# A change to a kernel

A Trainium2 kernel in Tile. Each change is traced through the code before it is run; then its result is given, and at the end why.

## The inputs

From the reference program:

~~~python
D_MODEL = 1024
BATCH = 1
SEQ = 256
DEPTH = 2
GRID_W = 64
CTX_LEN = 256
EPS = 1e-6
F32 = jnp.float32
MLA_HEADS = 8
MLA_NOPE = 64
MLA_ROPE = 32
MLA_V = 64
MLA_Q_LORA = 256
MLA_KV_LORA = 128
ROPE_NF = MLA_ROPE // 4
ROPE_BASE = 10000.0
Q_BLOCK = 128
HY_CH = 512
HY_ORDER = 2
HY_BANDS = 16
HY_EMB_DIM = 1 + 2 * HY_BANDS
HY_FILTER_WIDTH = 64
HY_SIN_FREQ = 1.0
HY_DECAY_TARGET = 1e-2
HY_FAST_DECAY = 0.3
HY_SLOW_DECAY = 1.5
HY_MIN_DECAY = math.log(HY_DECAY_TARGET) / HY_SLOW_DECAY
HY_MAX_DECAY = math.log(HY_DECAY_TARGET) / HY_FAST_DECAY
AB_IN = MLA_Q_LORA + MLA_KV_LORA + MLA_ROPE + (HY_ORDER + 1) * HY_CH
AB_OUT = MLA_HEADS * MLA_V + HY_CH
HG_EXPAND = 128
HG_HEADS = D_MODEL // HG_EXPAND
HG_WIDTH = HG_HEADS * HG_EXPAND
HG_CHUNK = 64
FFN_HIDDEN = 2816
N_EVEN = (DEPTH + 1) // 2
N_ODD = DEPTH // 2
kernel_name = 'hybrid_mla_hyena_hgrn2_prefix_dit'
~~~

The reference program's inputs, by name, type and shape:

~~~text
x: float32 [1, 256, 1024]
c: float32 [1, 1024]
ctx: float32 [1, 256, 1024]
c_ctx: float32 [1024]
mod_w: float32 [2, 1024, 6144]
mod_b: float32 [2, 6144]
norm1_g: float32 [2, 1024]
norm2_g: float32 [2, 1024]
ffn_w_up: float32 [2, 1024, 5632]
ffn_conv_w: float32 [2, 3, 5632]
ffn_conv_b: float32 [2, 5632]
ffn_w_down: float32 [2, 2816, 1024]
ab_w_in: float32 [1, 1024, 1952]
mla_q_norm_g: float32 [1, 256]
mla_w_q_b: float32 [1, 256, 768]
mla_kv_norm_g: float32 [1, 128]
mla_w_kv_b: float32 [1, 128, 1024]
hy_conv_w: float32 [1, 3, 1536]
hy_conv_b: float32 [1, 1536]
hy_w1: float32 [1, 33, 64]
hy_b1: float32 [1, 64]
hy_w2: float32 [1, 64, 64]
hy_b2: float32 [1, 64]
hy_w3: float32 [1, 64, 2048]
hy_bias: float32 [1, 2, 512]
ab_w_out: float32 [1, 1024, 1024]
hg_w_in: float32 [1, 1024, 5120]
hg_lb_logits: float32 [2, 2, 1024]
hg_norm_g: float32 [1, 128]
hg_w_out: float32 [1, 1024, 1024]
final_norm_g: float32 [1024]
~~~

## The kernel

This version passes the check below. Parts that the changes do not touch are left out, as marked.

~~~python
import math
from contextlib import ExitStack, contextmanager
import numpy as np
import concourse.bass as bass
import concourse.tile as tile
from concourse import mybir
F32 = mybir.dt.float32
F32R = mybir.dt.float32r
U8 = mybir.dt.uint8
AF = mybir.ActivationFunctionType
ALU = mybir.AluOpType
AX = mybir.AxisListType
PSUM = bass.MemoryType.PSUM
D = 1024
SEQ = 256
HID = 2816
NHB = HID // 128
EPS = 1e-6
# ... lines 19 to 29 stand in the diff
    for par in range(2):
        ang = 2.0 * np.pi * np.outer(2 * tp + par, f) / 512.0
        mats += [np.cos(ang), np.sin(ang)]
    for par in range(2):
        ang = 2.0 * np.pi * np.outer(f, 2 * tp + par) / 512.0
        mats += [np.cos(ang) / 256.0, np.sin(ang) / 256.0]
    c["dft"] = np.stack(mats, axis=1).reshape(128, 8 * 128).astype(np.float32)
    order = np.concatenate([np.arange(0, 256, 2), np.arange(1, 256, 2)])
# ... lines 38 to 42 left out
    lo, hi = math.log(1e-2) / 1.5, math.log(1e-2) / 0.3
# ... lines 44 to 47 left out
    row = np.repeat(np.arange(rows), 64).astype(np.float32)
    col = np.tile(np.arange(64), rows).astype(np.float32)
# ... lines 50 to 54 left out
        for half in range(2):
# ... lines 56 to 70 left out
NC0 = 128
OFF = dict(zip([n for n, _ in COLS], np.cumsum([0] + [k for _, k in COLS]).tolist()))
def host(inputs):
# ... lines 74 to 76 left out
    src["cols0"], src["cols1"] = np.ascontiguousarray(cols[:, :NC0]), np.ascontiguousarray(cols[:, NC0:])
    hyp = np.zeros((64, 386), np.float32)
    hyp[:33, 0:256] = c.pop("zfeat")
    hyp[:33, 256:320] = inputs["hy_w1"][0]
    hyp[:, 320:384] = inputs["hy_w2"][0]
    hyp[:, 384] = inputs["hy_b1"][0]
    hyp[:, 385] = inputs["hy_b2"][0]
# ... lines 84 to 89 stand in the diff
        self.ctx = ctx
        P = lambda name, bufs, **k: ctx.enter_context(tc.tile_pool(name=name, bufs=bufs, **k))
        self.const = P("const", 1)
        self.wp = P("wp", 1)
        self.RB, self.HB = 2, 4
        self.modb = "sc"
    def pool(self, name, side="left"):
        return self.tc.tile_pool(name=name, bufs=1, side=side, reuse_waits="tile")
# ... lines 98 to 107 left out
    def bank(self, tag):
        return self.ps.tile([128, 512], F32, tag=tag, bufs=self.nbank[tag], name=tag)
    def mmps(self):
        return self.bank("mm")
    def tpps(self):
        return self.bank("tp")
# ... lines 114 to 122 stand in the diff
        k, n = v.shape[1], v.shape[2]
        hi = self.wp.tile([128, 1024], F32R, tag="hi", bufs=self.HB, name="hi")
        lo = self.wp.tile([128, 1024], F32R, tag="lo", bufs=self.HB, name="lo")
        hv = hi[:, : k * n].rearrange("p (k n) -> p k n", k=k)
        lv = lo[:, : k * n].rearrange("p (k n) -> p k n", k=k)
        nc.scalar.copy(hv, v)
        nc.vector.tensor_tensor(lv, v, hv.bitcast(F32), op=ALU.subtract)
        return hv, lv
    def mm3(self, ps, l, r, start, stop):
        mm = self.nc.tensor.matmul
        mm(ps, lhsT=l[0], rhs=r[0], start=start, stop=False)
        mm(ps, lhsT=l[0], rhs=r[1], start=False, stop=False)
        return mm(ps, lhsT=l[1], rhs=r[0], start=False, stop=stop)
# ... lines 136 to 141 left out
    def gemm_b(self, actf, kbs, tiles, W, wkb0, c0, n, evac, last=1, behind=()):
        acc = {t: self.mmps() for t in tiles}
# ... lines 144 to 147 left out
        for g in groups:
            parts = []
            with self.after(behind if g is not groups[0] else ()):
                for c, m in g:
                    raw = self.load_raw(W, wkb0 + c, m, c0, n)
# ... lines 153 to 155 left out
            for t in tiles:
                with self.after(behind if t >= 2 else ()):
                    for s, e, (h, l) in parts:
                        for k in range(e):
                            kk = s + k
                            self.mm3(acc[t][:, :n], actf(kbs[kk], t), (h[:, k, :], l[:, k, :]), kk == 0, kk == nk - 1)
        for t in tiles:
            evac(t, acc[t])
    def setup(self):
        nc, A, const = self.nc, self.A, self.const
        ncol = sum(k for _, k in COLS)
# ... lines 167 to 254 stand in the diff
        return ss
    def modulate(self, pool, xns, s, layer, which, kps=range(4)):
        nc = self.nc
        for kp in kps:
            tp = self.tpps()
            for b in range(2):
                for i in range(2):
                    k = 2 * kp + b
                    nc.tensor.transpose(tp[:, b * 256 + i * 128 : b * 256 + i * 128 + 128],
                                        xns[i][:, k * 128 : k * 128 + 128], self.ident)
            h = pool.tile([128, 2, 256], F32, tag="hm", bufs=2, name="hm")
            for b in range(2):
# ... lines 267 to 273 stand in the diff
            dve = nc.vector.tensor_tensor(lo, h, hi.bitcast(F32), op=ALU.subtract)
        self.anchors = [act.ins, dve.ins]
    @contextmanager
    def after(self, anchors):
        with ExitStack() as st:
            for a in anchors:
                st.enter_context(self.tc.issue_after(a))
            yield
# ... lines 282 to 285 left out
    def resid(self, pool, G, sss=None):
        nc = self.nc
        def mk(c):
            def evac(t, ps):
                tmp = pool.tile([128, 512], F32, tag="rtmp", bufs=2, name="rtmp")
# ... lines 291 to 297 left out
    def act_t(self, kb, t):
        return self.ah[:, kb, t * 128 : t * 128 + 128], self.al[:, kb, t * 128 : t * 128 + 128]
    def conv3(self, y, ps, nseq, w, b):
        nc = self.nc
        nc.scalar.activation(y, ps, AF.Identity, scale=w[1], bias=b)
        yv = y.rearrange("p (s t) -> p s t", s=nseq)
# ... lines 304 to 314 stand in the diff
        gl = gpool.tile([128, pmax, ntok], F32R, name="gl")
# ... lines 316 to 324 stand in the diff
                    for b in (b0, b0 + 1):
# ... lines 326 to 332 stand in the diff
                            for k in range(8):
                                self.mm3(ps[b, kind][:, c], (h[:, k, :], l[:, k, :]),
                                         (self.ah[:, k, c], self.al[:, k, c]), k == 0, k == 7)
                        if sp == spl - 1:
                            ys = []
                            for kind in range(2):
                                y = pool.tile([128, ntok], F32, tag=f"y{kind}", bufs=2, name="y")
# ... lines 340 to 344 left out
                            nc.gpsimd.tensor_tensor(ys[1], ys[0], ys[1], op=ALU.mult)
                            nc.scalar.copy(gh[:, b - p0, :], ys[1])
                            nc.vector.tensor_tensor(gl[:, b - p0, :], ys[1], gh[:, b - p0, :].bitcast(F32), op=ALU.subtract)
                if fillers:
                    fillers.pop(0)()
            gt = lambda kb, t: (gh[:, kb, t * 128 : t * 128 + 128], gl[:, kb, t * 128 : t * 128 + 128])
            mkres = self.resid(gpool, G, sss if p1 == NHB else None)
# ... lines 352 to 357 stand in the diff
        C1, C2, C3 = 6.28125, 0.0019350051879882812, 3.019916e-07
        MAGIC = 12582912.0
        a = pool.tile([64, n], F32, tag="sa", bufs=1, name="sa")
        k = pool.tile([64, n], F32, tag="sk", bufs=1, name="sk")
        nc.vector.tensor_scalar(a, ps, bias, None, op0=ALU.add)
        nc.vector.tensor_scalar(k, a, 1.0 / (2.0 * math.pi), MAGIC, op0=ALU.mult, op1=ALU.add)
        nc.vector.tensor_scalar(k, k, -MAGIC, None, op0=ALU.add)
        for c in (C1, C2, C3):
            nc.vector.scalar_tensor_tensor(a, k, -c, a, op0=ALU.mult, op1=ALU.add)
        nc.vector.tensor_scalar(a, a, 3.1415925, -3.1415925, op0=ALU.min, op1=ALU.max)
        nc.scalar.activation(out, a, AF.Sin)
# ... lines 369 to 387 stand in the diff
        self.win = tmp.tile([128, 2, 512], F32, name="win")
        nc.sync.dma_start(out=self.win.rearrange("p a b -> p (a b)"), in_=A["win"])
        self.dft = sp.tile([128, 8, 128], F32, name="dft")
        nc.sync.dma_start(out=self.dft.rearrange("p a b -> p (a b)"), in_=A["dft"])
        self.K = [None, None]
    def spec_order(self, o, kp, tmp):
        nc, A = self.nc, self.A
        a2, w3 = self.spec_in
        win = self.win
        self.K[o] = kp.tile([128, 4, 512], F32, name=f"kspec{o}")
        pm = []
        for par in range(2):
            hf = tmp.tile([128, 512], F32, tag="hf", bufs=1, name="hf")
            hb = tmp.tile([128, 512], F32, tag="hb", bufs=1, name="hb")
            for d, h in ((0, hf), (1, hb)):
                pp = self.mmps()
                nc.tensor.matmul(pp, lhsT=a2[:, par * 128 : par * 128 + 128],
# ... lines 405 to 414 stand in the diff
            nc.gpsimd.tensor_tensor(m, hf, hb, op=ALU.subtract)
            pm.append((p, m))
        for ri in range(2):
# ... lines 418 to 420 left out
            es = tmp.tile([128, 512], F32, tag="es", bufs=1, name="es")
# ... lines 422 to 424 left out
    def long_conv(self, pool, src, s, o, hf, evac):
        nc = self.nc
        tp = self.bank("cv")
# ... lines 428 to 442 left out
        K = self.K[o]
# ... lines 444 to 458 left out
        ps = self.bank("cv")
        pv = ps.rearrange("p (c r t) -> p c r t", c=2, r=2)
# ... lines 461 to 475 left out
    def tok(self, t):
        return slice(t * 128, t * 128 + 128)
    def mla_z(self, pool, behind):
        nc, A = self.nc, self.A
        zq = [None] * 4
        ss = pool.tile([128, 8], F32, name="mss")
        sq = pool.tile([128, 256], F32, name="msq")
# ... lines 483 to 491 left out
        nc, A = self.nc, self.A
        zq, ss = self.zq, self.mss
# ... lines 494 to 509 left out
        tp = self.tpps()
        for t in range(4):
            nc.tensor.transpose(tp[:96, self.tok(t)], zq[t][:, 320:416], self.ident)
        self.kt = [mp.tile([96, 512], F32, name=f"kt{i}") for i in range(3)]
# ... lines 514 to 529 left out
        nc, A = self.nc, self.A
        raw = pool.tile([128, 640], F32, tag="hraw", bufs=1, name="hraw")
# ... lines 532 to 537 left out
        nc.vector.tensor_tensor(l, raw, h.bitcast(F32), op=ALU.subtract)
        self.hw = (h, l)
    def mla_head(self, pool, h):
# ... lines 541 to 543 left out
        ps = self.bank("sc")
# ... lines 545 to 552 left out
        ps = self.bank("sc")
# ... lines 554 to 561 left out
        for t in range(4):
# ... lines 563 to 574 left out
            dst = (ptx if t < 2 else ptc)[:, :, (t % 2) * 128 : (t % 2) * 128 + 128]
            nc.vector.tensor_copy(dst, tp[:, :n].rearrange("p (j c) -> p j c", c=128))
        self.pt[h % 2] = (ptx, ptc)
    def mla_pv(self, b, direct):
        nc = self.nc
        po = self.bank("po")
# ... lines 581 to 592 left out
    def mla_out(self, b, src=None):
# ... lines 594 to 597 left out
    def hy_proj(self, vx, c, behind=()):
        nc, A = self.nc, self.A
        raw = self.load_raw(A["ab_w_in"][0], 0, 8, 416 + c * 256, 256)
# ... lines 601 to 614 left out
    def layer0(self):
        nc, A, tc = self.nc, self.A, self.tc
        with ExitStack() as lc:
            sp = lc.enter_context(self.pool("hysp"))
            vrx = ExitStack()
            with self.banks("start", mm=4, tp=2, sc=2):
                hctx, rctx = ExitStack(), ExitStack()
                k0 = rctx.enter_context(self.pool("k0", "right"))
                s2x = ExitStack()
# ... lines 624 to 647 stand in the diff
                second = self.anchors
# ... lines 649 to 656 stand in the diff
                vx = [vxp.tile([128, 4, 512], F32, tag=f"vx{i}", bufs=1, name=f"vx{i}") for i in range(2)]
                hp = hctx.enter_context(self.pool("hyc"))
                mctx = ExitStack()
                mp = mctx.enter_context(self.pool("mla"))
            with self.banks("attn", mm=2, sc=2, cv=2, tp=1, po=1):
# ... lines 662 to 669 stand in the diff
                def conv2(s, hf):
                    def ev(pv):
                        x2 = self.conv_dst(vx[2], s, hf)
                        nc.vector.tensor_tensor(x2, pv, x2, op=ALU.mult)
                    self.long_conv(hp, vx[1], s, 1, hf, ev)
                def hy(c):
                    if c == 4:
                        rctx.close()
                        vx.append(vxp.tile([128, 4, 512], F32, tag="vx0", bufs=1, name="vx2"))
                        self.modp, self.MB = vrx.enter_context(self.pool("modab", "right")), 2
                        self.modb = "mm"
                    self.hy_proj(vx, c)
# ... lines 682 to 693 stand in the diff
                        hi = self.ah[:, 4 + 2 * hf : 6 + 2 * hf, s * 256 : s * 256 + 256]
                        lo = self.al[:, 4 + 2 * hf : 6 + 2 * hf, s * 256 : s * 256 + 256]
                        nc.scalar.copy(hi, z)
                        nc.gpsimd.tensor_tensor(lo, z, hi.bitcast(F32), op=ALU.subtract)
                mctx.close()
                hctx.close()
            with self.banks("conv", mm=4, sc=2, tp=2), self.pool("abo") as hp, self.pool("g1") as g1p:
# ... lines 701 to 708 stand in the diff
                    for c in range(2):
                        self.gemm_half(kb0, A["ab_w_out"][0], c, mk(c))
        with self.banks("ffn0", mm=5, tp=2, sc=1):
            with self.pool("n2", "right") as np_:
                self.norm_mod(np_, sss, (0, 1), 0, 1)
# ... lines 714 to 725 stand in the diff
    def gemm_half(self, kb0, W, c, evac):
        raw = self.load_raw(W, kb0, 4, c * 512, 512)
        w = [self.split_w(raw[:, s : s + 2, :]) for s in (0, 2)]
# ... lines 729 to 739 left out
    def lower_bounds(self, pool):
        nc = self.nc
        lg = self.cv("hg_lb_logits", 0, 32).rearrange("p (d r) -> p d r", d=2)
        m = pool.tile([128, 16], F32, name="lbm")
        e = pool.tile([128, 2, 16], F32, name="lbe")
        self.lb = self.const.tile([128, 16], F32, name="lb")
        self.omlb = self.const.tile([128, 16], F32, name="omlb")
        nc.vector.tensor_tensor(m, lg[:, 0, :], lg[:, 1, :], op=ALU.max)
        for d in range(2):
            nc.vector.tensor_tensor(e[:, d, :], lg[:, d, :], m, op=ALU.subtract)
        nc.scalar.activation(e, e, AF.Exp)
        nc.vector.tensor_tensor(m, e[:, 0, :], e[:, 1, :], op=ALU.add)
        nc.vector.reciprocal(m, m)
        for d in range(2):
            nc.vector.tensor_tensor(e[:, d, :], e[:, d, :], m, op=ALU.mult)
        nc.vector.tensor_tensor(self.lb, e[:, 0, :], e[:, 1, :], op=ALU.add)
        nc.vector.tensor_tensor(self.lb, self.lb, e[:, 0, :], op=ALU.subtract)
        nc.vector.tensor_scalar(self.omlb, self.lb, -1.0, 1.0, op0=ALU.mult, op1=ALU.add)
    def gla_proj(self, pool, hp):
        nc, A = self.nc, self.A
        W = A["hg_w_in"][0]
        pq = self.mmps()
        raw = self.load_raw(W, 0, 8, hp * 256, 256)
# ... lines 763 to 772 left out
        K = pool.tile([128, 2, 2, 512], F32, tag="gK", bufs=2, name="gK")
# ... lines 774 to 788 left out
    def gla_chain(self, pool, q, F, K):
        nc = self.nc
        Q = pool.tile([128, 2, 2, 256], F32, tag="gQ", bufs=2, name="gQ")
# ... lines 792 to 816 left out
        for lv in range(8):
# ... lines 818 to 832 left out
            elif lv < 7:
                if lv == 5:
                    pa = self.bank("ga")
                    pv = pa.rearrange("p (j c) -> p j c", j=4)
# ... lines 837 to 848 left out
                if lv == 6:
                    att = pool.tile([128, 4, 128], F32, tag="gatt", bufs=2, name="gatt")
                    nc.scalar.copy(att.rearrange("p a b -> p (a b)"), pa)
            else:
# ... lines 853 to 856 left out
                X = pool.tile([128, 4, 128], F32, tag="gX", bufs=2, name="gX")
# ... lines 858 to 864 left out
            for d in range(2):
                kv = self.fap(Kf, d * 1024 + ko + (0 if d == 0 else b), kd)
                tv = self.fap(Tf, d * tstep + to + (1 if d == 0 else 0), td)
                nc.vector.tensor_tensor(kv, kv, tv, op=ALU.mult)
            npair = 256 // (2 * b)
            for d in range(2):
                off = (1 - d) * 512 + (b if d == 0 else 0)
                qv = self.fap(Qf, off, [[256, 2], [2 * b, npair], [1, b]])
# ... lines 873 to 896 stand in the diff
            vc = slice(hd * 128, hd * 128 + 128)
            for t in range(2):
                j = 2 * i + t
                o = po[:, self.tok(j)]
                mm = nc.tensor.matmul
                mm(o, lhsT=att[:, j, :], rhs=self.vi[:, t, vc], start=True, stop=False)
# ... lines 903 to 912 stand in the diff
        tp = self.tpps()
        for j in range(4):
            nc.tensor.transpose(tp[:, self.tok(j)], os_[:, j, :], self.ident)
        nc.scalar.mul(self.oT[:, 2 * hp : 2 * hp + 2, :], tp.rearrange("p (a b) -> p a b", a=2), self.cv("hg_norm_g", 0))
    def layer1(self):
        nc, A = self.nc, self.A
        W = A["hg_w_in"][0]
        with self.banks("hg", mm=4, ga=2, tp=2):
# ... lines 921 to 927 stand in the diff
                nc.vector.tensor_copy(self.mask.rearrange("p a b -> p (a b)"), mraw[:, :160])
                self.vi = hg.tile([128, 4, D], F32, name="vi")
                self.oT = hg.tile([128, 8, 256], F32, name="oT")
                def values(c):
                    def evac(t, ps):
                        nc.scalar.copy(self.vi[:, t, c * 512 : c * 512 + 512], ps)
                    self.gemm_b(self.act_t, list(range(8)), [0, 1, 2, 3], W, 0, 3 * D + c * 512, 512, evac)
                def gate(c):
                    raw = self.load_raw(W, 0, 8, 4 * D + c * 256, 256)
                    ps = self.mmps()
                    for i in range(2):
                        h, l = self.split_w(raw[:, :, i * 128 : i * 128 + 128])
                        for k in range(8):
                            self.mm3(ps[:, i * 256 : i * 256 + 256], (h[:, k, :], l[:, k, :]),
                                     (self.ah[:, k, :256], self.al[:, k, :256]), k == 0, k == 7)
                    sg = hg.tile([128, 512], F32, tag=f"sg{c}", bufs=1, name="sg")
                    nc.scalar.activation(sg, ps, AF.Sigmoid)
                    nc.vector.tensor_tensor(sg, sg, ps, op=ALU.mult)
                    return sg
                def gated(c, sg):
                    sv = sg.rearrange("p (a b) -> p a b", a=2)
                    nc.vector.tensor_tensor(sv, sv, self.oT[:, 2 * c : 2 * c + 2, :], op=ALU.mult)
                    hi, lo = self.ah[:, 2 * c : 2 * c + 2, 256:512], self.al[:, 2 * c : 2 * c + 2, 256:512]
                    nc.scalar.copy(hi, sv)
                    nc.vector.tensor_tensor(lo, sv, hi.bitcast(F32), op=ALU.subtract)
                def part_out(acc, k0, k1):
                    for kb in range(k0, k1, 2):
                        raw = self.load_raw(A["hg_w_out"][0], kb, 2, 0, D)
                        w = [self.split_w(raw[:, i : i + 1, :]) for i in range(2)]
                        order = [(i, j) for i in range(2) for j in (0, 2, 1, 3)]
                        if kb == 6:
                            order = [(i, j + c) for j in (0, 1) for c in (0, 2) for i in range(2)]
                        for i, j in order:
# ... lines 961 to 968 stand in the diff
                    self.gla_out(gp, 0, *ch)
                    ch = self.gla_chain(gp, *pr)
                    pr = self.gla_proj(gp, 2)
                    self.gla_out(gp, 1, *ch)
                    ch2 = self.gla_chain(gp, *pr)
# ... lines 974 to 1015 stand in the diff
                    r = self.rstd(fp, s1, 1, D, "rs")
                    for c in range(2):
                        xs = self.x[:, t, c * 512 : c * 512 + 512]
                        nc.vector.scalar_tensor_tensor(xs, xs, r, fg[:, c * 512 : c * 512 + 512], op0=ALU.mult, op1=ALU.mult)
                        nc.sync.dma_start(out=self.out[t * 128 : t * 128 + 128, c * 512 : c * 512 + 512], in_=xs)
    def run(self):
        self.XN = 4
        self.PT = 2
# ... lines 1024 to 1032 stand in the diff
def build(tc, A, out):
    with ExitStack() as ctx:
        Kern(ctx, tc, A, out).run()
_INS = ["x", "ctx", "mod_w", "mod_b", "ffn_w_up", "ffn_w_down", "ab_w_in", "mla_w_q_b", "mla_w_kv_b", "hy_w3", "hy_bias",
        "ab_w_out", "hg_w_in", "hg_w_out", "final_norm_g"]
def kernel(**inputs):
# ... lines 1039 to 1041 left out
    arrays, A = {}, {}
    for name, a in host(inputs).items():
        arrays[f"in_{name}_dram"] = a
        A[name] = nc.dram_tensor(f"in_{name}_dram", a.shape, mybir.dt.from_np(a.dtype), kind="ExternalInput").ap()
# ... lines 1046 to 1050 left out
~~~

## The check

Each version is built for the chip and then run in the instruction-level simulator with its race detector on. The run must end, and the outputs must be finite and agree with the reference within bounds. A version can fail by a data race, a semaphore race, a deadlock, NaN or inf, wrong values, a read of memory that it has not written, or a refusal by the build. The simulator fills memory that was never written with NaN and refuses most reads of bytes that still belong to an earlier tile. Tile gives a tile its slot at its first write; tiles of one tag take their slots in the order in which the code first writes them, while other ready work may be reordered; a deadlock over slots is found when the kernel is built.

## Change 1, to the kernel above

~~~diff
--- before.py
+++ after.py
@@ -19,11 +19,6 @@
 def constants():
     c = {}
     c["ident"] = np.eye(128, dtype=np.float32)
-    selb = np.zeros((128, 2, 128), np.float32)
-    for j in range(4):
-        for s in range(2):
-            selb[32 * j + s, s, :] = 1.0
-    c["selb"] = selb.reshape(128, 256)
     f = np.arange(128) + 0.5
     tp = np.arange(128)
     mats = []
@@ -84,6 +79,7 @@
     src["hyp"] = hyp
     src.update(c)
     return src
+GSB = 2
 class Kern:
     def __init__(self, ctx, tc, A, out):
         self.tc, self.nc, self.A, self.out = tc, tc.nc, A, out
@@ -114,9 +110,10 @@
     def load_raw(self, W, kb0, nkb, c0, n):
         raw = self.wp.tile([128, 2048], F32, tag="raw", bufs=self.RB, name="raw")
         v = raw[:, : nkb * n].rearrange("p (k n) -> p k n", k=nkb)
-        self.nc.sync.dma_start(
+        dma = self.nc.sync.dma_start(
             out=v, in_=W[kb0 * 128 : (kb0 + nkb) * 128, c0 : c0 + n].rearrange("(k p) n -> p k n", p=128)
         )
+        self.raw_dma = dma.ins
         return v
     def split_w(self, v):
         nc = self.nc
@@ -167,88 +164,109 @@
         self.colt = const.tile([128, ncol], F32, name="col")
         nc.sync.dma_start(out=self.colt[:, :NC0], in_=A["cols0"])
         self.ident = const.tile([128, 128], F32, name="ident")
-        nc.scalar.dma_start(out=self.ident, in_=A["ident"])
         self.mhalf = const.tile([128, 16], F32, name="mhalf")
         nc.vector.memset(self.mhalf, -0.5)
+        self.identr = const.tile([128, 128], F32R, name="identr")
+        self.ah = const.tile([128, 8, 512], F32R, name="ah")
+        self.al = const.tile([128, 8, 512], F32R, name="al")
         self.cs = const.tile([128, 8, 32], F32, name="cs")
         nc.vector.memset(self.cs, 0.0)
-        self.bt = [const.tile([128, 512], F32, name=f"bt{i}") for i in range(2)]
-        for i in range(2):
-            nc.vector.memset(self.bt[i], 0.0)
-        self.bti = 0
-        self.ah = const.tile([128, 8, 512], F32R, name="ah")
-        self.al = const.tile([128, 8, 512], F32R, name="al")
-        self.modc = const.tile([128, 2, 4, 8, 2], F32, name="modc")
+        self.modc = const.tile([128, 2, 6, 8, 2], F32, name="modc")
         self.scal = const.tile([128, 2, 2, 8, 2], F32, name="scal")
     def cv(self, name, i, n=1):
         o = OFF[name] + i
         return self.colt[:, o : o + n]
-    def mod_chunk(self, layer, part, half, G=None, seqs=(0, 1)):
-        self.mod_finish(self.mod_row(layer, part, half), layer, part, half, G, seqs)
-    def mod_row(self, layer, part, half, tag="modrow"):
-        nc, A = self.nc, self.A
+    def mod_chunk(self, layer, part, half):
+        self.mod_finish(self.mod_row(layer, part, half), layer, part, half)
+    def mod_row(self, layer, part, half):
+        nc = self.nc
         c0 = part * D + half * 512
-        gate = part in (2, 5)
-        if gate:
-            bt = self.bt[self.bti]
-            self.bti ^= 1
-            bsrc = A["mod_b"][layer : layer + 1, c0 : c0 + 512]
-            nc.scalar.dma_start(out=bt[0:1, :], in_=bsrc)
-            nc.scalar.dma_start(out=bt[1:2, :], in_=bsrc)
         ps = self.bank(self.modb)
-        W = A["mod_w"][layer]
-        raws = []
-        if self.MB == 0:
-            for h in range(2):
-                raw = self.load_raw(W, 4 * h, 4, c0, 512)
-                raws += [raw[:, 0:2, :], raw[:, 2:4, :]]
-        for h in range(4 if self.MB else 0):
+        W = self.A["mod_w"][layer]
+        ops = []
+        for h in range(4):
             raw = self.modp.tile([128, 2, 512], F32, tag="mraw", bufs=self.MB, name="mraw")
             self.mod_dma = nc.sync.dma_start(out=raw, in_=W[h * 256 : h * 256 + 256, c0 : c0 + 512].rearrange("(k p) n -> p k n", p=128)).ins
-            raws.append(raw)
-        for kb in range(8):
-            j = kb % 4
-            pe = nc.tensor.matmul(ps[32 * j : 32 * j + 32, :], lhsT=self.cs[:, kb, :], rhs=raws[kb // 2][:, kb % 2, :],
-                                  start=(kb < 4), stop=(kb >= 4), tile_position=(0, 32 * j))
+            ops += [(self.cs[:, 2 * h + k, :], raw[:, k, :]) for k in range(2)]
+        for n, (l, r) in enumerate(ops):
+            j = n % 4
+            pe = nc.tensor.matmul(ps[32 * j : 32 * j + 32, :], lhsT=l, rhs=r, start=(n < 4), stop=(n >= len(ops) - 4),
+                                  tile_position=(0, 32 * j))
         self.mod_pe = pe.ins
-        row = self.modp.tile([128, 512], F32, tag=tag, bufs=2 if tag == "grow" else 1, name="modrow")
-        if gate:
-            nc.vector.tensor_tensor(row, ps, bt, op=ALU.add)
-        else:
-            nc.scalar.copy(row, ps)
+        row = self.modp.tile([128, 512], F32, tag="modrow", bufs=1, name="modrow")
+        nc.scalar.copy(row, ps)
         return row
-    def mod_finish(self, row, layer, part, half, G=None, seqs=(0, 1)):
-        nc = self.nc
-        if part in (2, 5):
-            for s in seqs:
-                pg = self.bank(self.modb)
-                nc.tensor.matmul(pg, lhsT=self.selb[:, s, :], rhs=row, start=True, stop=True)
-                nc.scalar.copy(G[:, s, half * 512 : half * 512 + 512], pg)
-        else:
-            pi = {0: 0, 1: 1, 3: 2, 4: 3}[part]
+    def mod_finish(self, row, layer, part, half):
+        nc = self.nc
+        pc = self.bank(self.modb)
+        for b in range(4):
+            pe = nc.tensor.transpose(pc[:, self.tok(b)], row[:, self.tok(b)], self.ident)
+        self.mod_pe = pe.ins
+        dst = self.modc[:, layer, part, half * 4 : half * 4 + 4, :]
+        bias = self.cv("mod_b", layer * 48 + part * 8 + half * 4, 4).unsqueeze(2).broadcast_to((128, 4, 2))
+        nc.vector.tensor_reduce(dst, pc.rearrange("p (b j r) -> p b r j", b=4, j=4)[:, :, 0:2, :], axis=AX.X, op=ALU.add)
+        nc.vector.tensor_tensor(dst, dst, bias, op=ALU.add)
+        if part in (1, 4):
+            gname = "norm1_g" if part == 1 else "norm2_g"
+            gc = self.cv(gname, layer * 8 + half * 4, 4).unsqueeze(2).broadcast_to((128, 4, 2))
+            sc = self.scal[:, layer, part // 3, half * 4 : half * 4 + 4, :]
+            nc.vector.scalar_tensor_tensor(sc, dst, 1.0, gc, op0=ALU.add, op1=ALU.mult)
+    def mod_vec(self, layer, part, half, seqs):
+        nc = self.nc
+        c0 = part * D + half * 512
+        W = self.A["mod_w"][layer]
+        acc = [self.modp.tile([128, 512], F32, tag="macc", bufs=2, name="macc") for s in seqs]
+        for h in range(4):
+            raw = self.modp.tile([128, 2, 512], F32, tag="mraw", bufs=self.MB, name="mraw")
+            nc.sync.dma_start(out=raw, in_=W[h * 256 : h * 256 + 256, c0 : c0 + 512].rearrange("(k p) n -> p k n", p=128))
+            for k in range(2):
+                for s in seqs:
+                    c, w = self.cs[:, 2 * h + k, s : s + 1], raw[:, k, :]
+                    if h == 0 and k == 0:
+                        nc.vector.tensor_scalar(acc[s], w, c, None, op0=ALU.mult)
+                    else:
+                        nc.vector.scalar_tensor_tensor(acc[s], w, c, acc[s], op0=ALU.mult, op1=ALU.add)
+        for s in seqs:
             pc = self.bank(self.modb)
             for b in range(4):
-                nc.tensor.transpose(pc[:, self.tok(b)], row[:, self.tok(b)], self.ident)
-            dst = self.modc[:, layer, pi, half * 4 : half * 4 + 4, :]
-            nc.vector.tensor_reduce(dst, pc.rearrange("p (b j r) -> p b r j", b=4, j=4)[:, :, 0:2, :], axis=AX.X, op=ALU.add)
-            bias = self.cv("mod_b", layer * 48 + part * 8 + half * 4, 4).unsqueeze(2).broadcast_to((128, 4, 2))
-            nc.gpsimd.tensor_tensor(dst, dst, bias, op=ALU.add)
-            if pi in (1, 3):
-                gname = "norm1_g" if pi == 1 else "norm2_g"
-                gc = self.cv(gname, layer * 8 + half * 4, 4).unsqueeze(2).broadcast_to((128, 4, 2))
-                sc = self.scal[:, layer, pi // 2, half * 4 : half * 4 + 4, :]
-                nc.gpsimd.tensor_scalar(sc, dst, 1.0, None, op0=ALU.add)
-                nc.gpsimd.tensor_tensor(sc, sc, gc, op=ALU.mult)
+                nc.tensor.transpose(pc[:, self.tok(b)], acc[s][:, self.tok(b)], self.ident)
+            dst = self.modc[:, layer, part, half * 4 : half * 4 + 4, s]
+            nc.vector.tensor_reduce(dst, pc.rearrange("p (b r) -> p b r", b=4), axis=AX.X, op=ALU.add)
+            nc.vector.tensor_tensor(dst, dst, self.cv("mod_b", layer * 48 + part * 8 + half * 4, 4), op=ALU.add)
+            if part in (1, 4):
+                gc = self.cv("norm1_g" if part == 1 else "norm2_g", layer * 8 + half * 4, 4)
+                nc.vector.scalar_tensor_tensor(self.scal[:, layer, part // 3, half * 4 : half * 4 + 4, s], dst, 1.0, gc,
+                                               op0=ALU.add, op1=ALU.mult)
+    def gate_rows(self, pool, G, layer, part, seqs):
+        nc = self.nc
+        n = len(seqs)
+        g = self.modc[:, layer, part, :, :n]
+        hi = pool.tile([128, 8, n], F32R, tag="ghi", bufs=1, name="ghi")
+        lo = pool.tile([128, 8, n], F32R, tag="glo", bufs=1, name="glo")
+        nc.vector.tensor_copy(hi, g)
+        nc.vector.tensor_tensor(lo, g, hi.bitcast(F32), op=ALU.subtract)
+        for s in seqs:
+            for c in range(2):
+                pg = self.bank(self.modb)
+                for k in range(4):
+                    for x in (hi, lo):
+                        col = x[:, 4 * c + k, s : s + 1].broadcast_to((128, 128))
+                        nc.tensor.matmul(pg[:, self.tok(k)], lhsT=col, rhs=self.identr, start=(x is hi), stop=(x is lo))
+                nc.scalar.copy(G[:, s, c * 512 : c * 512 + 512], pg)
     def square(self, pool, ss, t, c):
         sq = pool.tile([128, 512], F32, tag="sq", bufs=2, name="sq")
-        self.nc.scalar.activation(sq, self.x[:, t, c * 512 : c * 512 + 512], AF.Square, accum_out=ss[:, c : c + 1])
+        act = self.nc.scalar.activation(sq, self.x[:, t, c * 512 : c * 512 + 512], AF.Square, accum_out=ss[:, c : c + 1])
+        self.sq_act = act.ins
     def normed(self, pool, ss, t, inplace=False):
         nc = self.nc
         s1 = pool.tile([128, 1], F32, tag="s1", bufs=4, name="s1")
         nc.gpsimd.tensor_tensor(s1, ss[:, 0:1], ss[:, 1:2], op=ALU.add)
         r = self.rstd(pool, s1, 1, D, "rs")
         xn = self.x[:, t, :] if inplace else pool.tile([128, D], F32, tag="xn", bufs=self.XN, name="xn")
-        nc.vector.tensor_scalar(xn, self.x[:, t, :], r, None, op0=ALU.mult)
+        if inplace:
+            nc.scalar.mul(xn, self.x[:, t, :], r)
+        else:
+            self.xn_dve = nc.vector.tensor_scalar(xn, self.x[:, t, :], r, None, op0=ALU.mult).ins
         return xn
     def new_ss(self):
         ss = self.const.tile([128, 2], F32, tag="ss", bufs=8, name="ss")
@@ -267,7 +285,7 @@
                 k = 2 * kp + b
                 act = nc.scalar.activation(h[:, b, :], tp[:, b * 256 : b * 256 + 256], AF.Identity,
                                      scale=self.scal[:, layer, which, k, s : s + 1],
-                                     bias=self.modc[:, layer, 2 * which, k, s : s + 1])
+                                     bias=self.modc[:, layer, 3 * which, k, s : s + 1])
             hi = self.ah[:, 2 * kp : 2 * kp + 2, s * 256 : s * 256 + 256]
             lo = self.al[:, 2 * kp : 2 * kp + 2, s * 256 : s * 256 + 256]
             nc.vector.tensor_copy(hi, h)
@@ -304,11 +322,17 @@
         pv = ps.rearrange("p (s t) -> p s t", s=nseq)
         nc.vector.scalar_tensor_tensor(yv[:, :, 1:], pv[:, :, : SEQ - 1], w[0], yv[:, :, 1:], op0=ALU.mult, op1=ALU.add)
         nc.vector.scalar_tensor_tensor(yv[:, :, : SEQ - 1], pv[:, :, 1:], w[2], yv[:, :, : SEQ - 1], op0=ALU.mult, op1=ALU.add)
-    def ffn(self, pool, gpool, layer, nseq, G, fillers, sss):
+    def ffn_load(self, layer, b0):
+        W = self.A["ffn_w_up"][layer]
+        return [self.load_raw(W, 0, 8, kind * HID + b0 * 128, 256) for kind in range(2)]
+    def ffn_first(self, layer):
+        raws = self.ffn_load(layer, 0)
+        return raws, {(0, kind): self.split_w(raws[kind][:, :, :128]) for kind in range(2)}
+    def ffn(self, pool, gpool, layer, nseq, G, fillers, sss, first=None, behind=()):
         nc, A = self.nc, self.A
         ntok = nseq * 256
         tiles = list(range(2 * nseq))
-        W, Wd = A["ffn_w_up"][layer], A["ffn_w_down"][layer]
+        Wd = A["ffn_w_down"][layer]
         parts = [(0, 12), (12, 22)] if nseq == 2 else [(0, 22)]
         pmax = max(b - a for a, b in parts)
         gh = gpool.tile([128, pmax, ntok], F32R, name="gh")
@@ -316,9 +340,8 @@
         cw = lambda tap, blk: self.cv("ffn_conv_w", (layer * 3 + tap) * 44 + blk)
         for p0, p1 in parts:
             for b0 in range(p0, p1, 2):
-                rg = self.load_raw(W, 0, 8, b0 * 128, 256)
-                rv = self.load_raw(W, 0, 8, HID + b0 * 128, 256)
-                wt, ps = {}, {}
+                (rg, rv), wt = first if first and b0 == 0 else (self.ffn_load(layer, b0), {})
+                ps = {}
                 spl = 2 if (b0 == 0 and nseq == 2) else 1
                 w = ntok // spl
                 for sp in range(spl):
@@ -326,7 +349,9 @@
                         o = (b - b0) * 128
                         for kind, r in ((0, rg), (1, rv)):
                             if sp == 0:
-                                wt[b, kind] = self.split_w(r[:, :, o : o + 128])
+                                if (b, kind) not in wt:
+                                    with self.after(behind if b0 == 0 else ()):
+                                        wt[b, kind] = self.split_w(r[:, :, o : o + 128])
                                 ps[b, kind] = self.mmps()
                             h, l = wt[b, kind]
                             c = slice(sp * w, sp * w + w)
@@ -352,6 +377,8 @@
             for c in range(2):
                 self.gemm_b(gt, list(range(p1 - p0)), tiles, Wd, p0, c * 512, 512, mkres(c),
                             last=2 if (c == 1 and p1 == NHB) else 1)
+                if fillers:
+                    fillers.pop(0)()
     def sin_reduced(self, pool, out, ps, bias):
         nc = self.nc
         n = ps.shape[1]
@@ -369,19 +396,27 @@
     def spec_features(self, tmp):
         nc, A = self.nc, self.A
         hyp = tmp.tile([64, 386], F32, name="hyp")
-        nc.scalar.dma_start(out=hyp, in_=A["hyp"])
+        nc.sync.dma_start(out=hyp, in_=A["hyp"])
         z, w1, w2 = hyp[:33, 0:256], hyp[:33, 256:320], hyp[:, 320:384]
         b1, b2 = hyp[:, 384:385], hyp[:, 385:386]
-        w3 = tmp.tile([64, 2048], F32, name="hw3")
-        nc.sync.dma_start(out=w3, in_=A["hy_w3"][0])
+        w3 = tmp.tile([65, 2048], F32, name="hw3")
+        nc.gpsimd.memset(w3[64:65, :], 0.0)
+        nc.sync.dma_start(out=w3[:64, :], in_=A["hy_w3"][0])
+        nc.sync.dma_start(out=w3[64:65, :].rearrange("p (o d c) -> p o d c", o=2, d=2)[:, :, 0, :], in_=A["hy_bias"])
         a1 = tmp.tile([64, 256], F32, name="a1")
-        a2 = tmp.tile([64, 256], F32, name="a2")
+        a2 = tmp.tile([65, 256], F32, name="a2")
+        nc.gpsimd.memset(a2[64:65, :], 0.0)
+        nc.gpsimd.memset(a2[64:65, 0:1], 1.0)
         ps = self.tpps()
         nc.tensor.matmul(ps[:64, :256], lhsT=w1, rhs=z, start=True, stop=True)
         self.sin_reduced(tmp, a1, ps[:64, :256], b1)
         ps = self.tpps()
         nc.tensor.matmul(ps[:64, :256], lhsT=w2, rhs=a1, start=True, stop=True)
-        self.sin_reduced(tmp, a2, ps[:64, :256], b2)
+        self.sin_reduced(tmp, a2[:64, :], ps[:64, :256], b2)
+        ps = self.tpps()
+        for _ in range(5):
+            nc.tensor.matmul(ps[:, :256], lhsT=self.cs[:, 0:4, :], rhs=self.cs[:, :, :], start=True, stop=True)
+        nc.sync.dma_start(out=self.ident, in_=A["ident"])
         self.spec_in = (a2, w3)
     def spec_tables(self, sp, tmp):
         nc, A = self.nc, self.A
@@ -405,10 +440,7 @@
                                  rhs=w3[:, (2 * o + d) * 512 : (2 * o + d + 1) * 512], start=True, stop=True)
                 nc.vector.tensor_tensor(h, pp, win[:, par, :], op=ALU.mult)
             if par == 0:
-                dd = tmp.tile([1, 512], F32, tag="dd", bufs=1, name="dd")
-                nc.scalar.dma_start(out=dd, in_=A["hy_bias"][0, o : o + 1, :])
-                nc.vector.memset(hb[0:1, :], 0.0)
-                nc.vector.tensor_tensor(hf[0:1, :], hf[0:1, :], dd, op=ALU.add)
+                nc.gpsimd.memset(hb[0:1, :], 0.0)
             p = tmp.tile([128, 512], F32, tag="hp", bufs=2, name="hp")
             m = tmp.tile([128, 512], F32, tag="hmn", bufs=2, name="hmn")
             nc.vector.tensor_tensor(p, hf, hb, op=ALU.add)
@@ -624,24 +656,25 @@
                 s2 = s2x.enter_context(self.pool("spec"))
                 with self.pool("n1", "right") as np_, self.pool("start", "right") as st:
                     self.modp, self.MB = st, 8
+                    self.spec_features(s2)
                     nc.scalar.activation(self.cs[:, :, 0], self.cv("c", 0, 8), AF.Silu)
                     nc.scalar.activation(self.cs[:, :, 1], self.cv("c_ctx", 0, 8), AF.Silu)
-                    self.spec_features(s2)
                     self.spec_tables(sp, s2)
                     self.spec_order(0, k0, s2)
                     self.spec_order(1, sp, s2)
+                    self.mod_chunk(0, 0, 0)
                     self.load_x()
+                    self.mod_chunk(0, 1, 0)
                     sss = [self.new_ss() for _ in range(4)]
                     for t in range(4):
                         for c in range(2):
                             self.square(np_, sss[t], t, c)
                     xns = [self.normed(np_, sss[t], t, True) for t in range(4)]
-                    self.mod_chunk(0, 0, 0)
-                    self.mod_chunk(0, 1, 0)
+                    rowc = self.mod_row(0, 0, 1)
                     for s in range(2):
                         self.modulate(np_, xns[2 * s : 2 * s + 2], s, 0, 0, kps=(0, 1))
                     first = self.anchors
-                    self.mod_chunk(0, 0, 1)
+                    self.mod_finish(rowc, 0, 0, 1)
                     self.mod_chunk(0, 1, 1)
                     for s in range(2):
                         self.modulate(np_, xns[2 * s : 2 * s + 2], s, 0, 0, kps=(2, 3))
@@ -649,8 +682,10 @@
                 m1x = ExitStack()
                 m1 = m1x.enter_context(self.pool("mla1", "right"))
                 self.rope_t = sp.tile([96, 2, 256], F32, name="rope_t")
-                nc.gpsimd.dma_start(out=self.rope_t[64:96].rearrange("p a b -> p (a b)"), in_=A["rope"])
-                nc.gpsimd.dma_start(out=self.colt[:, NC0:], in_=A["cols1"])
+                with self.after([self.mod_dma]):
+                    nc.sync.dma_start(out=self.rope_t[64:96].rearrange("p a b -> p (a b)"), in_=A["rope"])
+                    nc.sync.dma_start(out=self.colt[:, NC0:], in_=A["cols1"])
+                nc.gpsimd.tensor_copy(self.identr, self.ident)
                 self.mla_z(m1, first + [self.mod_dma, self.mod_pe])
                 s2x.close()
                 vxp = lc.enter_context(self.pool("vx"))
@@ -662,8 +697,7 @@
                 self.hy_proj(vx, 0, second)
                 self.hy_proj(vx, 1)
                 self.mla_first(mp, m1)
-                self.selb = self.const.tile([128, 2, 128], F32, name="selb")
-                nc.gpsimd.dma_start(out=self.selb.rearrange("p a b -> p (a b)"), in_=A["selb"])
+                self.lower_bounds(m1)
                 m1x.close()
                 def conv1(s, hf):
                     self.long_conv(hp, vx[0], s, 0, hf, lambda pv: nc.scalar.copy(self.conv_dst(vx[0], s, hf), pv))
@@ -682,12 +716,11 @@
                 def prod(hf):
                     x1, y1 = vx[1][:, 2 * hf : 2 * hf + 2, :], vx[0][:, 2 * hf : 2 * hf + 2, :]
                     nc.gpsimd.tensor_tensor(x1, x1, y1, op=ALU.mult)
-                self.grow = []
                 with self.pool("mla2") as m2:
                     for op, *a in self.ORDER:
                         {"H": lambda h: self.mla_head(m2, h), "c1": conv1, "c2": conv2, "hy": hy, "pr": prod,
                          "pv": self.mla_pv, "mo": self.mla_out, "mod": self.mod_chunk,
-                         "g1": lambda h: self.grow.append(self.mod_row(0, 2, h, "grow"))}[op](*a)
+                         "modv": lambda *p: self.mod_vec(*p, (0, 1))}[op](*a)
                 for hf in range(2):
                     for s in range(2):
                         z = vx[2][:, 2 * hf : 2 * hf + 2, s * 256 : s * 256 + 256]
@@ -701,8 +734,7 @@
                 G = g1p.tile([128, 2, D], F32, name="G1")
                 self.modb = "sc"
                 self.load_x()
-                for h in range(2):
-                    self.mod_finish(self.grow[h], 0, 2, h, G)
+                self.gate_rows(g1p, G, 0, 2, (0, 1))
                 vrx.close()
                 sss = [self.new_ss() for _ in range(4)]
                 for kb0, mk in ((4, self.resid(hp, G)), (0, self.resid(hp, G, sss))):
@@ -714,12 +746,14 @@
             with self.pool("ffn0") as fp, self.pool("ffn0g") as fg:
                 self.modp, self.MB = fp, 4
                 G = fg.tile([128, 2, D], F32, name="G2")
-                fl = [lambda h=h: self.mod_chunk(0, 5, h, G=G) for h in range(2)]
-                for part in (0, 1, 3, 4):
-                    for h in range(2):
-                        if (part, h) in self.EARLY:
-                            continue
-                        fl.append(lambda p=part, h=h: self.mod_chunk(1, p, h))
+                def first_gate(h):
+                    with self.after(norm):
+                        self.mod_vec(0, 5, h, (0, 1))
+                norm = self.anchors
+                fl = [lambda h=h: first_gate(h) for h in range(2)]
+                fl += [lambda p=p, h=h: self.mod_vec(1, p, h, (0, 1) if p < 2 else (0,)) for p in range(6) for h in range(2)]
+                h1 = fl[1]
+                fl[1] = lambda: (h1(), self.gate_rows(fg, G, 0, 5, (0, 1)))
                 self.sss = [self.new_ss() for _ in range(4)]
                 self.ffn(fp, fg, 0, 2, G, fl, self.sss)
                 assert not fl
@@ -873,24 +907,27 @@
                 tq = self.fap(Tf, d * tstep + (0 if d == 0 else 1), [[512 // b, 2], [2, npair], [0, b]])
                 nc.gpsimd.tensor_tensor(qv, qv, tq, op=ALU.mult)
         return att, X, Q, K
-    def gla_out(self, pool, hp, att, X, Q, K):
-        nc = self.nc
-        tmp = lambda name: pool.tile([128, 4, 128], F32, tag="gkt", bufs=2, name=name)
+    def gla_state(self, pool, hp, K):
+        nc = self.nc
         pS = self.bank("ga")
         for i in range(2):
             tp = self.tpps()
             for d in range(2):
                 for t in range(2):
                     nc.tensor.transpose(tp[:, self.tok(2 * d + t)], K[:, d, i, 256 + t * 128 : 384 + t * 128], self.ident)
-            kt = tmp("gkt")
+            kt = pool.tile([128, 4, 128], F32, tag="gkt", bufs=2, name="gkt")
             nc.scalar.copy(kt.rearrange("p a b -> p (a b)"), tp)
             hd = 2 * hp + i
             for d in range(2):
                 for t in range(2):
                     nc.tensor.matmul(pS[:, self.tok(2 * i + d)], lhsT=kt[:, 2 * d + t, :],
                                      rhs=self.vi[:, 2 + t, hd * 128 : hd * 128 + 128], start=(t == 0), stop=(t == 1))
-        S = tmp("gS")
+        S = pool.tile([128, 4, 128], F32, tag="gS", bufs=GSB, name="gS")
         nc.scalar.copy(S.rearrange("p a b -> p (a b)"), pS)
+        return S
+    def gla_out(self, pool, hp, att, X, Q, K, S=None):
+        nc = self.nc
+        S = self.gla_state(pool, hp, K) if S is None else S
         po = self.bank("ga")
         for i in range(2):
             hd = 2 * hp + i
@@ -903,10 +940,10 @@
                 mm(o, lhsT=X[:, 2 * i + 1 - t, :], rhs=self.vi[:, 1 - t, vc], start=False, stop=False)
                 mm(o, lhsT=Q[:, 1, i, self.tok(t)], rhs=S[:, 2 * i, :], start=False, stop=False)
                 mm(o, lhsT=Q[:, 0, i, self.tok(t)], rhs=S[:, 2 * i + 1, :], start=False, stop=True)
-        os_, sq = tmp("gos"), tmp("gsq")
+        os_ = pool.tile([128, 4, 128], F32, tag="gos", bufs=1, name="gos")
         ss = pool.tile([128, 4], F32, tag="gss", bufs=2, name="gss")
         for j in range(4):
-            nc.scalar.activation(sq[:, j, :], po[:, self.tok(j)], AF.Square, accum_out=ss[:, j : j + 1])
+            nc.scalar.activation(os_[:, j, :], po[:, self.tok(j)], AF.Square, accum_out=ss[:, j : j + 1])
         r = self.rstd(pool, ss, 4, 128, "gr")
         nc.vector.tensor_tensor(os_, po.rearrange("p (a b) -> p a b", a=4), r.unsqueeze(2).broadcast_to((128, 4, 128)),
                                 op=ALU.mult)
@@ -921,7 +958,6 @@
             with self.pool("n3") as np_:
                 self.norm_mod(np_, self.sss, (0, 1), 1, 0)
             with self.pool("hg") as hg:
-                self.lower_bounds(hg)
                 self.mask = hg.tile([128, 5, 32], U8, name="mask")
                 mraw = self.wp.tile([128, 2048], F32, tag="raw", bufs=self.RB, name="raw")
                 nc.sync.dma_start(out=mraw[:, :160], in_=A["mask"])
@@ -961,8 +997,11 @@
                             c = slice(j // 2 * 512, j // 2 * 512 + 512)
                             (h, l), k = w[i], kb + i
                             self.mm3(acc[j], self.act_t(k, j % 2 + 2), (h[:, 0, c], l[:, 0, c]), k == 0, k == 7)
+                self.modb = "ga"
+                G = hg.tile([128, 1, D], F32, name="G3")
                 with self.pool("gla") as gp:
                     pr = self.gla_proj(gp, 0)
+                    self.gate_rows(hg, G, 1, 2, (0,))
                     ch = self.gla_chain(gp, *pr)
                     values(0)
                     pr = self.gla_proj(gp, 1)
@@ -974,42 +1013,34 @@
                     pr = self.gla_proj(gp, 3)
                     ch3 = self.gla_chain(gp, *pr)
                     values(1)
-                    self.gla_out(gp, 2, *ch2)
-                    self.modp, self.MB, self.modb = hg, 0, "mm"
-                    G = hg.tile([128, 1, D], F32, name="G3")
-                    sgs = []
-                    for c in range(4):
-                        sgs.append(gate(c))
-                        if c % 2 == 1:
-                            self.mod_chunk(1, 2, c // 2, G=G, seqs=(0,))
+                    S = [self.gla_state(gp, 2, ch2[3]), self.gla_state(gp, 3, ch3[3])]
+                    self.gla_out(gp, 2, *ch2, S[0])
+                    sgs = [gate(c) for c in range(4)]
                     for c in range(3):
                         gated(c, sgs[c])
                     acc = [self.mmps() for _ in range(4)]
-                    self.gla_out(gp, 3, *ch3)
+                    self.gla_out(gp, 3, *ch3, S[1])
                     gated(3, sgs[3])
                     part_out(acc, 0, 6)
                     part_out(acc, 6, 8)
                 with self.pool("hgo") as hgo:
                     sss = [self.new_ss() for _ in range(2)]
                     mk = self.resid(hgo, G, sss)
-                    g4x = ExitStack()
-                    g4 = g4x.enter_context(self.pool("g4", "right"))
-                    G = g4.tile([128, 1, D], F32, name="G4")
                     for j in (0, 2, 1, 3):
                         mk(j // 2)(j % 2, acc[j])
-                    self.modb = "ga"
-                    with self.pool("m4", "right") as self.modp:
-                        self.MB = 4
-                        for h in range(2):
-                            self.mod_chunk(1, 5, h, G=G, seqs=(0,))
+                    first = self.ffn_first(1)
         with self.banks("hgo", mm=5, tp=2):
             with self.pool("n4") as np_:
                 self.norm_mod(np_, sss, (0,), 1, 1)
-            with g4x, self.pool("ffn1") as fp:
+            self.modb = "tp"
+            with self.pool("ffn1") as fp:
+                G = fp.tile([128, 1, D], F32, name="G4")
                 fg = fp.tile([128, D], F32, name="fg")
                 nc.scalar.dma_start(out=fg, in_=A["final_norm_g"].partition_broadcast(128))
                 sss = [self.new_ss() for _ in range(2)]
-                self.ffn(fp, fp, 1, 1, G, [], sss)
+                self.modb = "tp"
+                fl = [lambda: self.gate_rows(fp, G, 1, 5, (0,))]
+                self.ffn(fp, fp, 1, 1, G, fl, sss, first, (self.sq_act, self.xn_dve))
                 for t in range(2):
                     s1 = fp.tile([128, 1], F32, tag="s1", bufs=2, name="s1")
                     nc.gpsimd.tensor_tensor(s1, sss[t][:, 0:1], sss[t][:, 1:2], op=ALU.add)
@@ -1024,9 +1055,8 @@
         self.pt = [None, None]
         self.ORDER = [("H", 0), ("c1", 0, 0), ("hy", 2), ("H", 1), ("pv", 0, False), ("c1", 1, 0), ("pr", 0), ("H", 2), ("c1", 0, 1), ("hy", 3),
                       ("H", 3), ("pv", 1, False), ("c1", 1, 1), ("pr", 1), ("hy", 4), ("H", 4), ("c2", 0, 0), ("mod", 0, 3, 0), ("H", 5),
-                      ("hy", 5), ("pv", 2, True), ("c2", 1, 0), ("mo", 0), ("mo", 1), ("H", 6), ("c2", 0, 1), ("mod", 0, 3, 1), ("g1", 0),
-                      ("c2", 1, 1), ("H", 7), ("g1", 1), ("pv", 3, True), ("mod", 0, 4, 0), ("mod", 0, 4, 1)]
-        self.EARLY = [a[2:] for a in self.ORDER if a[0] == "mod" and a[1] == 1]
+                      ("hy", 5), ("pv", 2, True), ("c2", 1, 0), ("mo", 0), ("mo", 1), ("H", 6), ("c2", 0, 1), ("mod", 0, 3, 1), ("mod", 0, 2, 0),
+                      ("c2", 1, 1), ("H", 7), ("mod", 0, 2, 1), ("pv", 3, True), ("mod", 0, 4, 0), ("mod", 0, 4, 1)]
         self.setup()
         self.layer0()
         self.layer1()
~~~

### Trace

1. Hunks in order.
 - `constants`, `GSB`: `selb` is dropped and `GSB = 2` is added. `load_raw` records its DMA.
 - `setup`: `bt` goes, `identr` comes, `modc` grows to 6 parts, and the `ident` DMA moves out.
 - `mod_row`/`mod_finish`: every part now goes through columns. New are `mod_vec` (tags `macc`, `mraw`) and `gate_rows` (tags `ghi`, `glo`, one `modb` bank per half). `normed` in place moves to ScalarE, and the `modulate` bias index becomes `3 * which`.
 - `ffn`: preloaded `first`, `behind`, and an extra filler pop.
 - `spec_features`/`spec_order`: row 64 carries the Hyena bias, and five dummy matmuls are added.
 - `layer0`: reordered; `identr` copy, `lower_bounds(m1)`, new fillers.
 - `gla_state` is split out, with the new tag `gS`, and `gla_out` takes the new tag `gos`. `layer1` computes both states early and calls `ffn_first`; `ORDER` uses `("mod", 0, 2, h)`.

2. `mod_row`: `ops` has 8 entries. n=0..3 start column tiles 0..3; n=4..7 stop them. Entry n uses `cs[:, n, :]` and weight block n, since 2h+k = n. Each start clears bits only in its own 32-partition quadrant, which matches the zero region the Trainium skill's PSUM page describes. All 128 partitions of `ps` are written before `nc.scalar.copy(row, ps)`. This closes.

3. `mod_finish` indices: `scal` uses `part // 3`, so 1→0 and 4→1. `modulate` reads `modc[..., 3 * which, ...]`, so 0→0 and 1→3. `modc` is [2,6,8,2], so part 5 fits. The bias column `layer * 48 + part * 8 + half * 4` peaks at 48+40+4 = 92 through 95, in a stride of 48 that leaves room for six parts. The filling lines of `COLS` are left out, though the stride was already used with part 4.

4. Is `modrow`, with bufs=1, held across another writer? `rowc = self.mod_row(0, 0, 1)` is followed by `modulate` (tp banks, `hm`), then `mod_finish(rowc...)`, then `mod_chunk(0,1,1)`. No second row is requested before the finish, so no slot cycle forms. `sc` has 2 banks and the row's bank is free once copied.

5. `gate_rows` numerics. `lhsT` is a [128,1] column broadcast to 128 columns and `rhs` is the identity, so out[m,n] = g[n] on every partition m. For k=0..3 the outputs are columns k·128..k·128+127 of one bank, `hi` with start and `lo` with stop. Does the start at k=1 hurt k=0? It clears bits and not data, and k=0 is already complete. The last trip, c=1 k=3, reads index 7 of 8. With seqs (0,), n=1 and s=0. `hi` and `lo` are F32R outputs of VectorE, the same form as in `modulate`.

6. Who writes `identr`? `nc.gpsimd.tensor_copy(self.identr, self.ident)` comes after the start block, and both operands are SBUF. The first reader is `gate_rows(g1p, ...)` in "conv", later in the code. `ident` is loaded by sync at the end of `spec_features`; its first reader is the transpose in `mod_chunk(0, 0, 0)`, also later. Both are ordered by tile tracking.

7. Spectrum bias. `w3` row 64 is cleared over 2048 columns, then the DMA writes [1,2,512] at d=0, i.e. columns 0..511 and 1024..1535. This equals `(2*o+d)*512` for d=0. The source `hy_bias` was indexed `[0, o:o+1, :]`, so it is [1,2,512] as well. `a2` row 64 is 0 except column 0, which is 1. `sin_reduced` writes only `a2[:64, :]`. All 65 contraction rows therefore hold data.

8. Does the new placement change the value? The bias now enters `pp` and is multiplied by `win[0, 0, :]`; before, it was added after the window. The removed code put it on row 0 of par 0, lag zero. The window is built from decay rates `lo, hi` and the reference constants name no additive shift, so exp(0)=1 would make both forms equal. The building lines are left out. For d=1 the row is zero and `hb[0:1]` is still cleared. No wrong value is shown.

9. Dummy matmuls: `cs[:, 0:4, :]` gives 4·32 = 128 stationary columns and `cs` gives 256 moving, into `ps[:, :256]`. `cs` is memset in `setup`, so the bytes are defined; the Silu writes follow as an ordinary write after read. The result has no reader. The [128,256] output against an [8,32] free shape agrees in element count. Whether the builder compares dims is not printed, so some doubt remains.

10. `mod_vec`: `macc` has 2 slots and at most two accumulators. h=0,k=0 initialises with `tensor_scalar`; the other seven blocks accumulate. Transposed, partition = output column and free = contraction partition; reducing 128 values per b gives [128,4], matching `dst`. The one `sc` bank is released by the reduce before the next s. In `ffn0`, `modb` is still "sc", which exists there.

11. Fillers: 2 + 12 = 14. Pops: 6 + 2 in part one, 5 + 2 in part two, 15 in all, so `assert not fl` holds. `G2` is filled at pop 2, before the first residual after pop 6. `norm` is bound before any filler runs. Layer 1 parts 2..5 write only s=0, and their readers use (0,). Layer 1 parts 0 and 1 use both.

12. `ffn_first(1)`: two `raw` slots, and two each of `hi`/`lo` out of 4. The norm between uses none of them. In `ffn`, b=0 finds (0,0) and (0,1), b=1 takes the other two, and b0=2 reloads after readers finish. The `behind` anchors, `sq_act` and `xn_dve`, are older ScalarE and VectorE instructions, so their edges point backward. The last gate is filled at the first pop, in a "tp" bank, before `resid` reads it.

13. GLA: `gla_chain` returns `att, X, Q, K`, so `ch2[3]` is K. `gS` has two slots: the earlier states of heads 0 and 1 are consumed before S[0] and S[1], both of which then live. `values(1)` precedes them, so `vi` columns 512..1023 exist. `pS` is copied out before `po` is taken; two `ga` banks suffice. In `os_`, Square on ScalarE writes, then VectorE overwrites; the tracked dependency orders them.

14. Space: const loses 4096 B of `bt` and 1024 B of `selb`, and gains 512 + 256 B. `gla` gains about 6 KiB (`gS` 4, `gos` 2), while `hg` loses its 2 KiB `modrow`. Net growth is near zero; no total can be formed.

15. `lower_bounds(m1)` reads `hg_lb_logits` after the `cols1` DMA in program order. Its outputs live in `const` and survive `m1x.close()`. `scalar.mul` with an AP scale is the form `gla_out` already uses.

16. Forecast: no step reached a failure. The riskiest new access is the 65-row contraction, closed by the three memsets and the `hy_bias` DMA into `w3[64:65, :]`. The remaining doubt is the unseen window row and the shape of the dummy matmul. The version is expected to pass.

Verdict before the run: it passes the check (chance of passing: 79 in 100).

### Result

The version passed the check.

## Why change 1 passed

A near version read memory that it had not written, or went out of bounds:

~~~text
RuntimeError: Attempt to read data for sbuf tensor modc_71 (id: 13) accessed memory that's partially uninitialized
~~~

From that version to this one:

~~~diff
--- before.py
+++ after.py
@@ -240,7 +240,8 @@
     def gate_rows(self, pool, G, layer, part, seqs):
         nc = self.nc
-        g = self.modc[:, layer, part, :, :]
-        hi = pool.tile([128, 8, 2], F32R, tag="ghi", bufs=1, name="ghi")
-        lo = pool.tile([128, 8, 2], F32R, tag="glo", bufs=1, name="glo")
+        n = len(seqs)
+        g = self.modc[:, layer, part, :, :n]
+        hi = pool.tile([128, 8, n], F32R, tag="ghi", bufs=1, name="ghi")
+        lo = pool.tile([128, 8, n], F32R, tag="glo", bufs=1, name="glo")
         nc.vector.tensor_copy(hi, g)
         nc.vector.tensor_tensor(lo, g, hi.bitcast(F32), op=ALU.subtract)
@@ -719,5 +720,6 @@
                     for op, *a in self.ORDER:
                         {"H": lambda h: self.mla_head(m2, h), "c1": conv1, "c2": conv2, "hy": hy, "pr": prod,
-                         "pv": self.mla_pv, "mo": self.mla_out, "mod": self.mod_chunk}[op](*a)
+                         "pv": self.mla_pv, "mo": self.mla_out, "mod": self.mod_chunk,
+                         "modv": lambda *p: self.mod_vec(*p, (0, 1))}[op](*a)
                 for hf in range(2):
                     for s in range(2):
@@ -745,5 +747,9 @@
                 self.modp, self.MB = fp, 4
                 G = fg.tile([128, 2, D], F32, name="G2")
-                fl = [lambda h=h: self.mod_chunk(0, 5, h) for h in range(2)]
+                def first_gate(h):
+                    with self.after(norm):
+                        self.mod_vec(0, 5, h, (0, 1))
+                norm = self.anchors
+                fl = [lambda h=h: first_gate(h) for h in range(2)]
                 fl += [lambda p=p, h=h: self.mod_vec(1, p, h, (0, 1) if p < 2 else (0,)) for p in range(6) for h in range(2)]
                 h1 = fl[1]
~~~

The place most easily broken is `modc`, which is never cleared. The fillers call `mod_vec(1, p, h, (0, 1) if p < 2 else (0,))`, so layer 1 parts 2 to 5 receive only column s=0. Column s=1 of those parts has no writer in the printed code. `gate_rows(hg, G, 1, 2, (0,))` and `gate_rows(fp, G, 1, 5, (0,))` then turn parts 2 and 5 into gate rows.

In this version `n = len(seqs)` is 1 there, and `g = self.modc[:, layer, part, :, :n]` takes 8 of the 16 values, all written. The layer 0 calls pass `(0, 1)`. Their parts 2 and 5 come from `mod_chunk`, which writes both columns, and from `mod_vec(0, 5, h, (0, 1))`.

The near version read `self.modc[:, layer, part, :, :]` into [128, 8, 2] tiles, although its matmuls would have used only column s. Its message names a read of `modc_71` that is "partially uninitialized". It does not name the instruction. Likely it is `nc.vector.tensor_copy(hi, g)` in the layer 1, part 2 call, the first in code order.

The deciding rule comes from the check and the message: a copy such as `nc.vector.tensor_copy(hi, g)` may read only written bytes, even where the extra result goes unused.

On a chip. No chip run of this version is shown, and a pass in the simulator leaves that open.

The trace in hindsight. The forecast was right. Step 11 decided it: parts 2 to 5 of layer 1 "write only s=0, and their readers use (0,)". Step 5 supplied n=1 but never tied `:n` to unwritten bytes, and step 16 named the 65-row contraction as riskiest instead.

Step 13 is false in "the earlier states of heads 0 and 1": hp 0 and 1 are head pairs, covering heads 0 to 3.

Step 8 rested on the left-out window lines and guessed a factor of 1 at lag zero; the pass shows the values agree within bounds. Step 9's doubt about the [128,256] output against the [8,32] free shape is settled for the build and simulator. Step 12 leaned on `norm_mod`, whose body is left out.

To carry over. When a producer is narrowed to some columns of a tile that is never cleared, compare each reader's whole access pattern with the written columns, including values that later instructions ignore.
